# A change to a kernel

A Trainium2 kernel in Tile. Each change is traced through the code before it is run; then its result is given, and at the end why.

## The inputs

From the reference program:

~~~python
D_MODEL = 1024
BATCH = 1
SEQ = 512
DEPTH = 1
N_HEADS = 8
HEAD_DIM = 64
ATTN_WIDTH = N_HEADS * HEAD_DIM
MOBA_BLOCK = 256
MOBA_TOPK = 3
MOBA_Q_CHUNK = 64
POOL_WINDOWS = (2, 4, 8, 16)
POOL_GROUPS = len(POOL_WINDOWS)
POOL_WIDTH = D_MODEL // 2
POOL_GROUP_WIDTH = POOL_WIDTH // POOL_GROUPS
N_BRANCHES = 2
IN_WIDTH = 3 * ATTN_WIDTH + POOL_WIDTH + N_BRANCHES * D_MODEL
REL_BUCKETS = 32
REL_MAX_DIST = 128
N_EXPERT_GROUPS = 4
EXPERTS_PER_GROUP = 8
N_EXPERTS = N_EXPERT_GROUPS * EXPERTS_PER_GROUP
EXPERT_TOPK = 2
D_EXPERT = D_MODEL // 2
N_MOD = 6
EPS = 1e-6
NEG_INF = -1e30
kernel_name = "hybrid_moba_pool_hmoe_adaln_block"
_drawn_inputs = setup_inputs
def setup_inputs(seed: int = 0) -> dict:
    key = jax.random.key(seed)
    ks = jax.random.split(key, 22)
    f32 = jnp.float32
    D = D_MODEL
    PGW = POOL_GROUP_WIDTH
    def nrm(k, shape, s):
        return jax.random.normal(k, shape, f32) * s
    return {
        "x": nrm(ks[0], (BATCH, SEQ, D), 1.0),
        "c": nrm(ks[1], (BATCH, D), 1.0),
        "w_ada": nrm(ks[2], (DEPTH, D, N_MOD * D), 0.5 * D ** -0.5),
        "b_ada": nrm(ks[3], (DEPTH, N_MOD * D), 0.02),
        "norm1_g": 1.0 + nrm(ks[4], (DEPTH, D), 0.05),
        "w_in": nrm(ks[5], (DEPTH, D, IN_WIDTH), D ** -0.5),
        "b_gate": nrm(ks[6], (DEPTH, N_BRANCHES * D), 0.02),
        "rel_bias": nrm(ks[7], (REL_BUCKETS, N_HEADS), 0.5),
        "pool_w": nrm(ks[8], (DEPTH, POOL_GROUPS, PGW, PGW), PGW ** -0.5),
        "pool_scale": 1.0 + nrm(ks[9], (DEPTH, POOL_WIDTH), 0.1),
        "w_branch_attn": nrm(ks[10], (DEPTH, ATTN_WIDTH, D), ATTN_WIDTH ** -0.5),
        "w_branch_pool": nrm(ks[11], (DEPTH, POOL_WIDTH, D), POOL_WIDTH ** -0.5),
        "w_out": nrm(ks[12], (DEPTH, D, D), D ** -0.5),
        "norm2_g": 1.0 + nrm(ks[13], (DEPTH, D), 0.05),
        "w_router_group": nrm(ks[14], (DEPTH, D, N_EXPERT_GROUPS), D ** -0.5),
        "b_router_group": nrm(ks[15], (DEPTH, N_EXPERT_GROUPS), 0.01),
        "w_router_expert": nrm(ks[16], (DEPTH, D, N_EXPERTS), D ** -0.5),
        "b_router_expert": nrm(ks[17], (DEPTH, N_EXPERTS), 0.01),
        "w_expert_gate": nrm(ks[18], (DEPTH, N_EXPERTS, D, D_EXPERT), D ** -0.5),
        "w_expert_up": nrm(ks[19], (DEPTH, N_EXPERTS, D, D_EXPERT), D ** -0.5),
        "w_expert_down": nrm(ks[20], (DEPTH, N_EXPERTS, D_EXPERT, D), D_EXPERT ** -0.5),
        "norm_f_g": 1.0 + nrm(ks[21], (D,), 0.05),
    }
def setup_inputs(seed=0):
    import zlib
    import numpy as np
    out = dict(_drawn_inputs(seed))
    spreads = {}
    factors = {'b_ada': 3.203,
     'norm1_g': 4.895,
     'b_gate': 8.0,
     'rel_bias': 4.289,
     'pool_scale': 3.345,
     'norm2_g': 3.212,
     'b_router_group': 26.183,
     'b_router_expert': 8.0}
    for name, (base, spread) in spreads.items():
        noise = np.random.default_rng([zlib.crc32(name.encode()), seed]).standard_normal(out[name].shape)
        drawn = base * np.exp(spread * noise) if base else spread * noise
        out[name] = jnp.asarray(drawn.astype(out[name].dtype))
    for name, factor in factors.items():
        out[name] = (out[name] * factor).astype(out[name].dtype)
    return out
~~~

## The kernel

This version passes the check below. Parts that the changes do not touch are left out, as marked.

~~~python
import math
from contextlib import ExitStack
import numpy as np
import concourse.bass as bass
import concourse.tile as tile
from concourse import mybir
from concourse._compat import with_exitstack
F32 = mybir.dt.float32
F32R = mybir.dt.float32r
BF16 = mybir.dt.bfloat16
FP16 = mybir.dt.float16
I32 = mybir.dt.int32
U32 = mybir.dt.uint32
AF = mybir.ActivationFunctionType
ALU = mybir.AluOpType
AX = mybir.AxisListType
P = 128
S = 512
D = 1024
NT = S // P
KD = D // P
HEADS = 8
DH = 64
AW = HEADS * DH
KA = AW // P
WINDOWS = (2, 4, 8, 16)
BUCKETS = 32
MAX_DIST = 128
GROUPS = 4
PER_GROUP = 8
EXPERTS = GROUPS * PER_GROUP
DE = 512
KE = DE // P
CAP = 64
EPS = 1e-6
NEG = -1e30
PADU = 16
NR = 8 + EXPERTS
X_UP, W_UP = 1024.0, 32768.0
C_ID, C_IOTA, C_PM, C_TRI, C_RC = 0, 128, 193, 197, 325
C_W = 341
C_KEEP = 197
# ... lines 43 to 53 left out
    nf = np.maximum(n, 1).astype(np.float32)
# ... lines 55 to 70 left out
):
    nc = tc.nc
    def pool(name, side="left", **kw):
        stack = ExitStack()
        p = stack.enter_context(tc.tile_pool(name=name, side=side, reuse_waits="tile", **kw))
        return p, stack
    PS = bass.MemoryType.PSUM
    cp, cp_end = pool("cp", bufs=1)
    dp = ctx.enter_context(tc.tile_pool(name="dp", bufs=1, space=bass.MemoryType.DRAM))
    r1, r1_end = pool("r1", bufs=4)
# ... lines 81 to 83 left out
    c4, c4_end = pool("c4", bufs=5)
    ra, ra_end = pool("ra", bufs=1)
    def mid(shape, dt, name):
        return c4.tile(shape, dt, tag="c4", name=name)
    def tiny(kind, shape, dt, name):
        return tp.tile(shape, dt, tag=kind, name=name)
    x2 = x[0]
    out2 = out[0]
# ... lines 92 to 96 left out
    def psm(name):
        return ps0.tile([P, 512], F32, tag="misc", bufs=2, name=name)
    NPR = 52
    prow = ra.tile([NPR, P], F32, name="prow")
    nc.scalar.dma_start(prow[0:8, :], c[0].rearrange("(k p) -> k p", p=P))
    ct = cp.tile([P, C_KEEP], F32, name="ct")
# ... lines 103 to 109 left out
    xt = st.tile([P, NT, D], F32, name="xt")
# ... lines 111 to 113 left out
    STEPS = [(0, 1), (1, 1), (2, 1), (3, 1), (4, 2), (6, 2)]
    rings, first = [r1, r0], []
    def load0(shape, name, *parts):
        t = rings[0].tile(shape, F32, tag="r", name=name)
        rings.reverse()
        for at_, src in parts:
            nc.sync.dma_start(t[at_], src.rearrange("(k p) n -> p k n", p=P))
        return t
# ... lines 122 to 130 left out
    neghalf = cp.tile([P, 1], F32, name="neghalf")
    ones = cp.tile([P, P], BF16, name="ones")
    ident16 = cp.tile([P, P], FP16, name="ident16")
    onesf = ra.tile([P, 32], F32, name="onesf")
    cpad = ra.tile([P, KD, 32], F32, name="cpad")
    def load_cols(w, name, col, nk, n=512):
        ts = []
        for k0 in range(0, nk, 4):
            t = r1.tile([P, 4, n], F32, tag="r", name=f"{name}_{k0}")
            nc.sync.dma_start(
                t, w[k0 * P : (k0 + 4) * P, col : col + n].rearrange("(k p) n -> p k n", p=P)
            )
            ts.append(t)
        return ts
    def rstd_of(ss, name):
        ms = tiny("ms", [P, 1], F32, f"ms_{name}")
        nc.vector.tensor_scalar(ms, ss, 1.0 / D, EPS, op0=ALU.mult, op1=ALU.add)
        r = tiny("rs", [P, 1], F32, f"rs_{name}")
        nc.gpsimd.tensor_tensor(r, ms, neghalf, op=ALU.pow)
        return r
    xT = st.tile([P, KD, 512], F32, name="xT")
    sums = {}
    def x_square(i):
        sums[i] = tiny("ss", [P, 1], F32, f"ss1_{i}")
        junk = st.tile([P, D], BF16, tag="junk", name=f"junk{i}")
        nc.scalar.activation(junk, xt[:, i, :], AF.Square, accum_out=sums[i])
    def x_rstd(i):
        sums[i] = rstd_of(sums[i], f"n1_{i}")
    def x_scale(i):
        nc.vector.tensor_scalar_mul(xt[:, i, :], xt[:, i, :], sums[i])
    def x_turn(i):
        xi = xt[:, i, :]
        for h in range(2):
            tag = ("xT", "xT", "v0", "v1", "v2", "v3", "xT", "xT")[2 * i + h]
            ps = ps0.tile([P, 512], F32, tag=tag, bufs=2 if tag == "xT" else 1, name=f"xT_ps{i}_{h}")
# ... lines 166 to 172 left out
            else:
                nc.vector.tensor_copy(dst, src)
    def split(dst_h, dst_l, src, sub=nc.vector):
        nc.scalar.copy(dst_h, src)
        sub.tensor_sub(dst_l, src, dst_h.bitcast(F32))
    def mm3(ps, ah, al, bh, bl, start, stop):
        nc.tensor.matmul(ps, lhsT=ah, rhs=bh, start=start, stop=False)
        nc.tensor.matmul(ps, lhsT=ah, rhs=bl, start=False, stop=False)
        nc.tensor.matmul(ps, lhsT=al, rhs=bh, start=False, stop=stop)
    hTh = ra.tile([P, KD, 512], F32R, name="hTh")
    hTl = ra.tile([P, KD, 512], F32R, name="hTl")
    cols = ra.tile([P, 2, KD], F32, name="cols")
    ku_ps = []
    parts = {}
    def step_weights(k0, nk, wvk, ada):
        wh = mid([P, nk, 512], F32R, f"wvh{k0}")
        wl = mid([P, nk, 512], F32R, f"wvl{k0}")
        split(wh, wl, wvk[:, :, P : P + 512], nc.gpsimd if nk == 1 else nc.vector)
        kuh = st.tile([P, 2, 2, P], F32R, tag="kuh", bufs=2, name=f"kuh{k0}")
        kul = st.tile([P, 2, 2, P], F32R, tag="kul", bufs=2, name=f"kul{k0}")
        for n in range(2):
            split(kuh[:, 0:nk, n, :], kul[:, 0:nk, n, :], wvk[:, :, 640 * n : 640 * n + P], nc.gpsimd)
        parts[k0] = wh, wl, kuh, kul
    def step_sums(k0, nk, wvk, ada):
        aps, w = psm(f"ada_ps{k0}"), nk * P
        for v in range(2):
            for k in range(KD):
                g = 32 * (k % 4)
                nc.tensor.matmul(
                    aps[g : g + 32, v * w : v * w + w], lhsT=cpad[:, k, :], rhs=ada[v][:, k, :],
                    start=(k < 4), stop=(k >= KD - 4),
                )
        R = parts["R", k0] = st.tile([P, 512], F32, tag="R", bufs=2, name=f"R{k0}")
        nc.scalar.copy(R[:, 0:w], aps[:, 0:w])
        nc.vector.tensor_copy(R[:, w : 2 * w], aps[:, w : 2 * w])
    def step_cols(k0, nk, wvk, ada):
# ... lines 209 to 216 left out
        shift, scale = (cols[:, v, k0 : k0 + nk] for v in range(2))
        nc.vector.tensor_add(shift, cps[:, 0:nk], pcol[:, 36 + k0 : 36 + k0 + nk])
        nc.vector.tensor_add(scale, cps[:, nk : 2 * nk], pcol[:, 44 + k0 : 44 + k0 + nk])
        nc.vector.scalar_tensor_tensor(scale, scale, 1.0, pcol[:, 8 + k0 : 8 + k0 + nk], op0=ALU.add, op1=ALU.mult)
    def step_h(k0, nk, wvk, ada, ms=range(2)):
        for k in [k0 + m for m in ms if m < nk]:
            v = xT[:, k, :]
            nc.vector.tensor_scalar(v, v, cols[:, 1, k : k + 1], cols[:, 0, k : k + 1], op0=ALU.mult, op1=ALU.add)
            split(hTh[:, k, :], hTl[:, k, :], v)
    def step_v(k0, nk, wvk, ada, m, tiles):
        wh, wl, _, _ = parts[k0]
        k = k0 + m
        for i in tiles:
            ts_ = slice(i * P, (i + 1) * P)
            mm3(v_ps[i], hTh[:, k, ts_], hTl[:, k, ts_], wh[:, m, :], wl[:, m, :], k == 0, k == KD - 1)
    def step_ku(k0, nk, wvk, ada, m):
        _, _, kuh, kul = parts[k0]
        k = k0 + m
        for n in range(2):
            if k == 0:
                ku_ps.append(ps0.tile([P, 512], F32, tag="xT", bufs=2, name=f"ku_ps{n}"))
            mm3(ku_ps[n], kuh[:, m, n, :], kul[:, m, n, :], hTh[:, k, :], hTl[:, k, :], k == 0, k == KD - 1)
    with tc.manual_schedule(engines={getattr(mybir.EngineType, n) for n in ("PE", "Activation", "DVE", "Pool")}):
# ... lines 240 to 248 left out
        ccol = ra.tile([P, 8], F32, name="ccol")
        nc.vector.tensor_copy(ccol, pc_ps[:, 0:8])
        th = ra.tile([P, 8], F32, name="th")
        nc.scalar.activation(th, ccol, AF.Tanh, scale=0.5)
        x_rstd(1)
        nc.vector.tensor_scalar_mul(ccol, ccol, 0.5)
        cact = cp.tile([P, KD], F32, name="cact")
# ... lines 256 to 270 left out
        pcol = ra.tile([P, NPR], F32, name="pcol")
        nc.vector.tensor_copy(pcol, pc_ps[:, 0:NPR])
        x_turn(3)
        v_ps = [ps0.tile([P, 512], F32, tag=f"v{i}", name=f"v_ps{i}") for i in range(NT)]
# ... lines 275 to 293 left out
        bgh = ra.tile([P, 16], F32, name="bgh")
        nc.vector.tensor_scalar_mul(bgh, pcol[:, 16:32], 0.5)
    oneh = r0.tile([BUCKETS + 1, 640 + HEADS], F32, tag="r", name="oneh")
# ... lines 297 to 300 left out
    bias_sb = st.tile([HEADS, 640], F32, name="bias_sb")
    for c0, n in ((0, 512), (512, 128)):
# ... lines 303 to 305 left out
    bias_d = dp.tile([HEADS, 640], F32, name="bias_d")
    nc.gpsimd.dma_start(bias_d, bias_sb)
    bias_s = dp.tile([HEADS, P, 640], F32, name="bias_s")
# ... lines 309 to 314 left out
    for which, off, wb in (("p", D, w_branch_pool[0]), ("a", 0, w_branch_attn[0])):
        for cc in range(0, 8, 2):
            t = r1.tile([P, KD, 256], F32, tag="r", name=f"z{which}{cc}")
# ... lines 318 to 326 left out
    at, at_end = pool("at", side="right", bufs=1)
    yAh = ya.tile([P, 4, 512], F32R, name="yAh")
    yAl = ya.tile([P, 4, 512], F32R, name="yAl")
    vsb = at.tile([P, NT, AW], F32, name="vsb")
    qT = at.tile([P, 4, 512], F32, name="qT")
    kT = at.tile([P, 4, 512], F32, name="kT")
    yPh = at.tile([P, 4, 512], F32R, name="yPh")
    yPl = at.tile([P, 4, 512], F32R, name="yPl")
    ct1 = at.tile([P, C_W - C_KEEP], F32, name="ct1")
    pw = at.tile([P, 4, P], F32, name="pw")
    nc.sync.dma_start(ct1, consts[:, C_KEEP:])
    nc.sync.dma_start(pw, pool_w[0].rearrange("g c d -> c g d"))
    tri = cp.tile([P, P], BF16, name="tri")
# ... lines 340 to 342 left out
    def utile(name):
        return au.tile([P, PADU + S], F32, tag="u", bufs=4, name=name)
# ... lines 345 to 352 left out
    def job(name, raws, ccol, nk, rh, rl):
        place[name] = len(jobs)
        jobs.append((name, raws, ccol, nk, rh, rl))
# ... lines 356 to 365 left out
    def prep(n):
        if n >= len(jobs) or n in ready:
            return
        name, raws, ccol, nk, _, _ = jobs[n]
        if nk == KD:
            wh, wl = mid([P, nk, P], F32R, f"{name}_h"), mid([P, nk, P], F32R, f"{name}_l")
        else:
            w2 = mid([P, 2, nk, P], F32R, f"{name}_hl")
            wh, wl = w2[:, 0], w2[:, 1]
        for g in range(nk // 4):
            split(wh[:, 4 * g : 4 * g + 4, :], wl[:, 4 * g : 4 * g + 4, :], raws[g][:, :, ccol : ccol + P])
        ready[n] = wh, wl
    def proj(name):
        n = place[name]
        prep(n)
        prep(n + 1)
        wh, wl = ready[n]
        _, _, _, nk, rh, rl = jobs[n]
        ps = ps1.tile([P, 512], F32, tag="pj", bufs=3, name=f"{name}_ps")
        for k in range(nk):
            mm3(ps, wh[:, k, :], wl[:, k, :], rh[:, k, :], rl[:, k, :], k == 0, k == nk - 1)
        return ps
    def qk_proj(hp):
        nc.scalar.mul(qT[:, hp, :], proj(f"q{hp}"), -(DH ** -0.5))
        if hp < 3:
            nc.vector.tensor_copy(kT[:, hp, :], proj(f"k{hp}"))
    def attention(hp):
        bts = []
        for e in range(2):
            bt = at.tile([P, 512], F32, tag="bt", bufs=2, name=f"bt{hp}_{e}")
# ... lines 396 to 399 left out
        y_ps = ps1.tile([P, 512], F32, tag="y", name=f"y{hp}")
        for i in range(NT):
            n = (i + 1) * P
            sps = [ps1.tile([P, 512], F32, tag="sc", bufs=2, name=f"s{hp}_{i}_{e}") for e in range(2)]
            for e in range(2):
                nc.tensor.matmul(
                    sps[e][:, 0:n], lhsT=qT[64 * e : 64 * e + 64, hp, i * P : (i + 1) * P],
                    rhs=kT[64 * e : 64 * e + 64, hp, 0:n], start=True, stop=True,
                )
            pts = []
            for e in range(2):
                s = at.tile([P, 512], F32, tag="sm", bufs=3, name=f"sm{hp}_{i}_{e}")
                mn = tiny("mx", [P, 1], F32, f"mn{hp}_{i}_{e}")
                nc.vector.tensor_tensor_reduce(
                    s[:, 0:n], sps[e][:, 0:n], bts[e][:, 512 - n : 512], scale=1.0, scalar=-NEG,
                    op0=ALU.add, op1=ALU.min, accum_out=mn,
                )
                l = tiny("l", [P, 1], F32, f"l{hp}_{i}_{e}")
                nc.scalar.activation(s[:, 0:n], s[:, 0:n], AF.Exp, bias=mn, scale=-1.0, accum_out=l)
                rl = tiny("rl", [P, 1], F32, f"rl{hp}_{i}_{e}")
                nc.vector.reciprocal(rl, l)
                nc.vector.tensor_scalar_mul(s[:, 0:n], s[:, 0:n], rl)
                tps = ps1.tile([P, 512], F32, tag="tp", bufs=2, name=f"tp{hp}_{i}_{e}")
                for j in range(i + 1):
                    nc.tensor.transpose(tps[:, j * P : (j + 1) * P], s[:, j * P : (j + 1) * P], ident)
                pt = at.tile([P, 512], F32, tag="pt", bufs=2, name=f"pt{hp}_{i}_{e}")
                if e == 0:
                    nc.scalar.copy(pt[:, 0:n], tps[:, 0:n])
                else:
                    nc.vector.tensor_copy(pt[:, 0:n], tps[:, 0:n])
                pts.append(pt)
            for j in range(i + 1):
                for e in range(2):
                    nc.tensor.matmul(
                        y_ps[64 * e : 64 * e + 64, i * P : (i + 1) * P],
                        lhsT=vsb[:, j, (2 * hp + e) * DH : (2 * hp + e + 1) * DH],
                        rhs=pts[e][:, j * P : (j + 1) * P], start=(j == 0), stop=(j == i),
                    )
        split(yAh[:, hp, :], yAl[:, hp, :], y_ps)
    pooled = {}
    def pool_in(g):
        w = WINDOWS[g]
        u = u0 if g == 0 else utile(f"u{g}")
        nc.gpsimd.memset(u[:, 0:PADU], 0.0)
        if g:
            nc.scalar.copy(u[:, PADU:], proj(f"u{g}"))
        a, sh = u, 1
        while sh < w:
# ... lines 448 to 452 left out
        d = utile(f"d{g}")[:, 0:S]
        nc.vector.scalar_tensor_tensor(d, a[:, PADU:], 1.0 / w, u[:, PADU:], op0=ALU.mult, op1=ALU.subtract)
        e = tiny("de", [P, 16], F32, f"de{g}")
        nc.vector.tensor_mul(e[:, 0 : w - 1], a[:, PADU : PADU + w - 1], ct1[:, C_RC - C_KEEP : C_RC - C_KEEP + w - 1])
        nc.vector.tensor_sub(d[:, 0 : w - 1], e[:, 0 : w - 1], u[:, PADU : PADU + w - 1])
        pooled[g] = d
    def pool_out(g):
        ps = ps1.tile([P, 512], F32, tag="pj", bufs=3, name=f"pw_ps{g}")
        nc.tensor.matmul(ps, lhsT=pw[:, g, :], rhs=pooled[g], start=True, stop=True)
        sc = pcol[:, 32 + g : 33 + g]
        nc.scalar.mul(yPh[:, g, :], ps, sc)
        nc.vector.scalar_tensor_tensor(
            yPl[:, g, :], ps, sc, yPh[:, g, :].bitcast(F32), op0=ALU.mult, op1=ALU.subtract
        )
    rows_d = [dp.tile([2, D], F32, name=f"rows_d{r}") for r in range(2)]
    gacc = {}
    def ada_step(n):
        r, k, v = n // 16, n // 2 % 8, n % 2
        if n % 16 == 0:
            g = gacc[r] = ga.tile([P, 2, D], F32, tag="gacc", name=f"gacc{r}")
# ... lines 473 to 476 left out
        t = mo.tile([P, D], F32, tag="ad", bufs=2, name=f"ada2_{n}")
        c0 = (2 * r + 2 + v) * D
        nc.sync.dma_start(t, wad[k * P : (k + 1) * P, c0 : c0 + D])
        g = gacc[r][:, v, :]
        if v and k % 2:
            nc.scalar.mul(t, t, cact[:, k : k + 1])
            nc.gpsimd.tensor_add(g, g, t)
        else:
            nc.vector.scalar_tensor_tensor(g, t, cact[:, k : k + 1], g, op0=ALU.mult, op1=ALU.add)
        if n % 16 == 15:
            ps = ps1.tile([P, 512], F32, tag="y", name=f"gs_ps{r}")
            for v in range(2):
                for h in range(2):
                    j = 32 * (2 * v + h)
                    nc.tensor.matmul(
                        ps[j : j + 32, :], lhsT=onesf, rhs=gacc[r][:, v, 512 * h : 512 * h + 512], start=True, stop=True
                    )
            t = ga.tile([P, 512], F32, tag="g", bufs=3, name=f"grow{r}")
            nc.scalar.copy(t, ps)
            nc.scalar.dma_start(rows_d[r].rearrange("v (h n) -> (v h) n", h=2), t[0:P:32, :])
    def gate(which, cc):
        g = ga.tile([P, 512], F32, tag="g", bufs=3, name=f"g{which}{cc}")
        b0 = cc if which == "a" else 8 + cc
        nc.scalar.activation(g, proj(f"z{which}{cc}"), AF.Tanh, bias=bgh[:, b0 : b0 + 1], scale=0.5)
        return g
    def gated(which, cc, dst, g=None):
        g = gate(which, cc) if g is None else g
        ps = proj(f"b{which}{cc}")
        nc.vector.scalar_tensor_tensor(g if dst is None else dst, g, 1.0, ps, op0=ALU.add, op1=ALU.mult)
        return g
    def pool_gated(h):
        for q in range(4):
            gated("p", 4 * h + q, mpool[h][:, q, :], zp0 if h == q == 0 else None)
            ada_step(8 * h + 2 * q)
            ada_step(8 * h + 2 * q + 1)
# ... lines 512 to 527 left out
    au_end.close()
    mo, mo_end = pool("mo", bufs=1)
    mpool = [mo.tile([P, 4, 512], F32, name=f"mpool{h}") for h in (1, 0)][::-1]
    pool_gated(0)
    attention(3)
    pool_gated(1)
    at_end.close()
    r2, r2_end = pool("r2", side="right", bufs=3)
    r3, r3_end = pool("r3", side="right", bufs=4)
    ctx.push(r2_end)
    ctx.push(r3_end)
    ring, count = [r2, r2, r2], [0]
    def load_tile(shape, src, name):
        t = ring[count[0] % len(ring)].tile(shape, F32, tag="r", name=name)
        if isinstance(src, list):
            for e, s_ in enumerate(src):
                nc.sync.dma_start(t[:, e], s_)
            count[0] += 1
            return t
        load = nc.sync.dma_start(t, src)
        if 8 <= count[0] < 18:
            tc.keep_in_program_order(load)
        count[0] += 1
        return t
    EXPERT_W = {"g": (w_expert_gate, 4), "u": (w_expert_up, 4), "d": (w_expert_down, 2)}
    def load_part(p, nm, half, dyn=None):
        w, nk = EXPERT_W[nm]
        ts = []
        for e in range(2):
            src = w[0, 2 * p + e] if dyn is None else w[0, bass.ds(dyn * 2 + e, 1)].rearrange("a k n -> (a k) n")
            src = src[half * nk * P : (half + 1) * nk * P].rearrange("(k p) n -> p k n", p=P)
            ts.append(load_tile([P, nk, 2048 // nk], src, f"e{nm}{p}_{e}_{half}"))
        return ts
    def of_parts(get):
        return {nm: lambda k, e, nk=nk, h=[get(nm, half) for half in range(2)]: h[k // nk][e][:, k % nk] for nm, (_, nk) in EXPERT_W.items()}
    def load_last(p):
        def two(nm, k0, nk, cs, name):
            src = [EXPERT_W[nm][0][0, 2 * p + e, k0 * P : (k0 + nk) * P, cs].rearrange("(k p) n -> p k n", p=P) for e in range(2)]
            return load_tile([P, 2, nk, cs.stop - cs.start], src, name)
        first = slice(0, 512)
        ts = {nm: [two(nm, k, 2, first, f"e{nm}{p}_{k}") for k in range(0, KD if nm != "d" else KE, 2)] for nm in "gud"}
        quarters = [two("d", 0, KE, slice(c0, c0 + 256), f"ed{p}_c{c0}") for c0 in (512, 768)]
        ws = {nm: lambda k, e, t=ts[nm]: t[k // 2][:, e, k % 2] for nm in "gu"}
        ws["d"] = lambda k, e, c0: (ts["d"][k // 2][:, e, k % 2] if c0 == 0 else quarters[c0 // 256 - 2][:, e, k])
        return ws
    PARTS = [(nm, half) for nm in "gud" for half in range(2)]
    loaded = {}
    wo = {}
    def load_out(t, kk):
        wo[t, kk] = r1.tile([P, 2, D], F32, tag="r", name=f"wo{t}_{kk}")
        nc.sync.dma_start(
            wo[t, kk], w_out[0, 2 * kk * P : (2 * kk + 2) * P, :].rearrange("(k p) n -> p k n", p=P)
        )
# ... lines 581 to 586 left out
    for t in range(2):
        mixh.append(r3.tile([P, KD, 256], F32R, tag="r", name=f"mixh{t}"))
        mixl.append(r3.tile([P, KD, 256], F32R, tag="r", name=f"mixl{t}"))
    for cc in range(8):
        g = gated("a", cc, None)
        (nc.vector if cc == 7 else nc.gpsimd).tensor_add(g, g, mpool[cc // 4][:, cc % 4, :])
        for t in range(2):
            split(mixh[t][:, cc, :], mixl[t][:, cc, :], g[:, 256 * t : 256 * t + 256])
# ... lines 595 to 610 left out
    r4, r4_end = pool("r4", bufs=1)
    ctx.push(r4_end)
    c4, c4_end = pool("c4b", bufs=1)
    ctx.push(c4_end)
    ring += [r4] + [r3] * 2 + [r1] * 4 + [r5a] + [r7] * 2 + [r5] * 2 + [r4s] + [r3] * 2
    rh, rh_end = pool("rh", bufs=1)
    ctx.push(rh_end)
    acc = rh.tile([P, NT, D], F32, name="acc")
    attn = [rh.tile([P, D], F32, tag="h2", bufs=NT, name=f"attn{i}") for i in range(NT)]
    h2 = []
    g1row = rh.tile([P, D], F32, tag="grow", name="g1row")
    ou, ou_end = pool("ou", bufs=1)
    oh0 = ou.tile([P, NT, P], FP16, name="oh0")
    Wt, Wt1 = (ou.tile([P, NT, EXPERTS], F32, name=f"Wt{n}") for n in range(2))
    for i in range(NT):
        nc.sync.dma_start(acc[:, i, :], x2[i * P : (i + 1) * P, :])
    nc.sync.dma_start(g1row, rows_d[0][0:1].broadcast_to([P, D]))
    g0.append(load_tile([P, 4, DE], w_expert_gate[0, 1, 512:1024].rearrange("(k p) n -> p k n", p=P), "eg0_1_1"))
    loaded[0, "g", 0], loaded[0, "g", 1] = g0[0:2], g0[2:4]
    for half in range(2):
# ... lines 631 to 635 left out
    def psj(name):
        return pj.tile([P, 512], F32, tag="pj", name=name)
    def psa(name):
        return pa.tile([P, 512], F32, tag="pa", name=name)
    def accv(i):
        return acc[:, i, :]
    wr = ou.tile([P, KD, NR], F32, name="wr")
    nc.gpsimd.memset(wr[:, :, 4:8], 0.0)
    nc.sync.dma_start(wr[:, :, 0:4], w_router_group[0].rearrange("(k p) e -> p k e", p=P))
    nc.sync.dma_start(wr[:, :, 8:NR], w_router_expert[0].rearrange("(k p) e -> p k e", p=P))
    rbias = ou.tile([P, NR], F32, name="rbias")
    nc.gpsimd.memset(rbias[:, 4:8], NEG)
    nc.sync.dma_start(rbias[:, 0:4], b_router_group.broadcast_to([P, 4]))
    nc.sync.dma_start(rbias[:, 8:NR], b_router_expert.broadcast_to([P, EXPERTS]))
    lg = ou.tile([P, NT, NR], F32, name="lg")
    def rt(shape, dt, name):
        return ou.tile(shape, dt, name=name)
# ... lines 653 to 662 left out
    ss2 = cp.tile([P, NT, 2], F32, name="ss2")
    def out_begin(t):
        alloc = psa if t == 0 else psj
        return [[alloc(f"o_ps{t}_{i}_{h}") for h in range(2)] for i in range(2)]
    def out_split(t, k):
        p = (c4, r5a, r5, r5, r4s)[(8 * t + k) % 5]
        if p is c4:
            wh, wl = c4.tile([P, D], F32R, tag="X", name=f"woh{t}_{k}"), c4.tile([P, D], F32R, tag="Y", name=f"wol{t}_{k}")
        else:
            w2 = p.tile([P, 2, D], F32R, tag="r", name=f"wohl{t}_{k}")
            wh, wl = w2[:, 0], w2[:, 1]
        split(wh, wl, wo[t, k // 2][:, k % 2, :])
        return wh, wl
    def out_tile(t, k, pss, i, wh, wl):
        a, b = mixh[t][:, k, i * P : (i + 1) * P], mixl[t][:, k, i * P : (i + 1) * P]
        for h in range(2):
            cs = slice(512 * h, 512 * h + 512)
            mm3(pss[i][h], a, b, wh[:, cs], wl[:, cs], k == 0, k == KD - 1)
    halves, AHEAD = {}, 3
    def out_ahead(n):
        if n < 2 * KD and n not in halves:
            halves[n] = out_split(n // KD, n % KD)
    def out_step(t, k, pss, tiles=(0, 1)):
        for n in range(AHEAD + 1):
            out_ahead(8 * t + k + n)
        for i in tiles:
            out_tile(t, k, pss, i, *halves[8 * t + k])
    posm = cp.tile([P, NT, EXPERTS], F32, name="posm")
    def residual(i, pss):
        for h in range(2):
            cs = slice(512 * h, 512 * h + 512)
            nc.vector.tensor_mul(attn[i][:, cs], pss[h], g1row[:, cs])
        for h in range(2):
            cs = slice(512 * h, 512 * h + 512)
            (nc.gpsimd if i < 3 else nc.vector).tensor_add(
                accv(i)[:, cs], accv(i)[:, cs], attn[i][:, cs]
            )
    def router(i):
        h2Ts = []
        for h in range(2):
# ... lines 703 to 707 left out
            h2T = tu.tile([P, 4, P], F32, tag="h2T", name=f"h2T_{i}_{h}")
# ... lines 709 to 719 left out
        ps = psa(f"lg_ps{i}")
# ... lines 721 to 727 left out
        ms = tiny("ms", [P, 1], F32, f"ms2_{i}")
# ... lines 729 to 732 left out
        nc.gpsimd.tensor_tensor(r, ms, neghalf, op=ALU.pow)
# ... lines 734 to 754 left out
    def normed(i):
        h2.append(rh.tile([P, 2, D], FP16, tag="h2", bufs=NT, name=f"h2_{i}"))
        for h in range(2):
            cs = slice(512 * h, 512 * h + 512)
            nc.scalar.activation(h2[i][:, 0, cs], accv(i)[:, cs], AF.Copy, scale=rstd2[i])
            nc.vector.scalar_tensor_tensor(
                h2[i][:, 1, cs], accv(i)[:, cs], rstd2[i], h2[i][:, 0, cs], op0=ALU.mult, op1=ALU.subtract
            )
# ... lines 763 to 775 left out
    def affine(dst, src, k):
        a, b = a2col[:, k : k + 1], s2col[:, k : k + 1]
        if k % 2:
            nc.vector.tensor_scalar(dst, src, a, b, op0=ALU.mult, op1=ALU.add)
        else:
            nc.scalar.activation(dst, src, AF.Identity, bias=b, scale=a)
    def gather_part(p, ps, i, oh, ks):
        for k in ks:
            for a in range(2):
                nc.tensor.matmul(
                    ps[:, (k % 4) * P : (k % 4 + 1) * P], lhsT=h2[i][:, a, k * P : (k + 1) * P], rhs=oh[:, i, :],
                    start=(i == a == 0 and k == ks[0]), stop=(i == NT - 1 and a == 1 and k == ks[-1]),
                )
# ... lines 789 to 792 left out
    r24 = tu.tile([24, P], F32, tag="h2T", name="r24")
    nc.gpsimd.dma_start(r24[0:8, :], rows_d[1][0].rearrange("(k p) -> k p", p=P))
    nc.gpsimd.dma_start(r24[8:16, :], norm2_g[0].rearrange("(k p) -> k p", p=P))
    nc.gpsimd.dma_start(r24[16:24, :], rows_d[0][1].rearrange("(k p) -> k p", p=P))
    ps = psj("r24_ps")
    nc.tensor.transpose(ps[:, 0:24], r24, ident[0:24, 0:24])
    col24 = cp.tile([P, 24], F32, name="col24")
    nc.vector.tensor_copy(col24, ps[:, 0:24])
    a2col = cp.tile([P, KD], F32, name="a2col")
    nc.vector.tensor_scalar(a2col, col24[:, 0:8], 1.0, 1.0 / X_UP, op0=ALU.add, op1=ALU.mult)
    nc.vector.tensor_mul(a2col, a2col, col24[:, 8:16])
    s2col = col24[:, 16:24]
    s2b = [tu.tile([P, 4, P], F32, tag="h2T", name=f"s2b{h}") for h in range(2)]
    for h in range(2):
        nc.gpsimd.tensor_copy(s2b[h], s2col[:, 4 * h : 4 * h + 4].unsqueeze(2).broadcast_to([P, 4, P]))
    ps = psj("rb_ps")
    for k in range(KD):
        nc.tensor.matmul(ps[:, 0:NR], lhsT=s2b[k // 4][:, k % 4, :], rhs=wr[:, k, :], start=(k == 0), stop=(k == KD - 1))
    nc.vector.tensor_add(rbias, rbias, ps[:, 0:NR])
    nc.vector.tensor_tensor(wr, wr, a2col.unsqueeze(2).broadcast_to([P, KD, NR]), op=ALU.mult)
    for k in (KD - 2, KD - 1):
        out_step(0, k, pss[0])
    pss.append(out_begin(1))
    pos_ps = psa("pos_ps")[:, 0 : NT * EXPERTS].rearrange("p (i e) -> p i e", i=NT)
    lgs = {}
    out_step(1, 0, pss[1])
# ... lines 819 to 827 left out
    norm2(1, lgs[1])
    if True:
        out_step(1, 4, pss[1])
    normed(1)
# ... lines 832 to 837 left out
    def one_hot0(i):
        one_hot(posm[:, i : i + 1, 0:2], oh0[:, i : i + 1])
# ... lines 840 to 853 left out
    g2row = rh.tile([P, D], F32, tag="grow", name="g2row")
    nc.gpsimd.dma_start(g2row, rows_d[1][1:2].broadcast_to([P, D]))
    def gather_x(p, pm, oh):
        XT = c4.tile([P, KD, P], F32, tag="X", name=f"XT{p}")
        pss = [psa(f"XT_ps{p}_{h}") for h in range(2)]
        if p == 0:
            for i in range(NT):
                for h in range(2):
                    gather_part(p, pss[h], i, oh, range(4 * h, 4 * h + 4))
        else:
            one_hot(pm, oh)
        for h in range(2):
            if p != 0:
                for i in range(NT):
                    gather_part(p, pss[h], i, oh, range(4 * h, 4 * h + 4))
            for q in range(4):
                affine(XT[:, 4 * h + q, :], pss[h][:, q * P : (q + 1) * P], 4 * h + q)
        return XT
    def gather_w(p, oh, wsl):
        ps = psa(f"w_ps{p}")
        for i in range(NT):
            nc.tensor.matmul(
                ps[:, 0:4], lhsT=oh[i], rhs=wsl[:, i], start=(i == 0), stop=(i == NT - 1)
            )
        sw4 = tiny("sw4", [P, 4], F32, f"sw4_{p}")
        nc.vector.tensor_mul(sw4, ps[:, 0:4], ct[:, C_PM : C_PM + 4])
        sw = tiny("sw", [P, 1], F32, f"sw_{p}")
        nc.vector.tensor_reduce(sw, sw4, axis=AX.X, op=ALU.add)
        ps = psa(f"ohT_ps{p}")
        for i in range(NT):
            nc.tensor.matmul(ps[:, i * P : (i + 1) * P], lhsT=oh[i], rhs=ident16, start=True, stop=True)
        return sw, ps
    def gather_t(p, ps):
        ohT = ex.tile([P, S], F32R, tag="ohT", bufs=2, name=f"ohT{p}")
        nc.scalar.copy(ohT, ps)
        return ohT
    def gather(p, pm, wsl):
        oh = ex.tile([P, NT, P], FP16, tag="oh", name=f"oh{p}")
        XT = gather_x(p, pm, oh)
        sw, ps = gather_w(p, [oh[:, i, :] for i in range(NT)], wsl)
        return XT, gather_t(p, ps), sw
    def hidden(p, ws, XT):
        pss = []
        for nm in ("g", "u"):
            ps = psj(f"{nm}_ps{p}")
            for k in range(KD):
                for e in range(2):
                    nc.tensor.matmul(
                        ps[64 * e : 64 * e + 64, :], lhsT=XT[:, k, 64 * e : 64 * e + 64],
                        rhs=ws[nm](k, e), start=(k == 0), stop=(k == KD - 1),
                    )
            pss.append(ps)
        H = c4.tile([P, DE], F32, tag="Y", name=f"H{p}")
        nc.scalar.activation(H, pss[0], AF.Silu)
        nc.vector.tensor_mul(H, H, pss[1])
        return H
    def down(p, ws, H, sw):
        ps = psj(f"HT_ps{p}")
        for q in range(KE):
            nc.tensor.transpose(ps[:, q * P : (q + 1) * P], H[:, q * P : (q + 1) * P], ident)
        HT = ex.tile([P, KE, P], F32, tag="HT", name=f"HT{p}")
        nc.scalar.copy(HT, ps.rearrange("p (q t) -> p q t", q=KE))
        pieces = [(0, 512), (512, 256), (768, 256)] if p == NP - 1 else [(0, 512), (512, 512)]
        for n, (c0, w) in enumerate(pieces):
            ps = psj(f"y_ps{p}_{n}")[:, 0:w]
            for k in range(KE):
                for e in range(2):
                    rhs = ws["d"](k, e, c0) if p == NP - 1 else ws["d"](k, e)[:, c0 : c0 + w]
                    nc.tensor.matmul(
                        ps[64 * e : 64 * e + 64, :], lhsT=HT[:, k, 64 * e : 64 * e + 64],
                        rhs=rhs, start=(k == 0), stop=(k == KE - 1),
                    )
            cs = slice(c0, c0 + w)
            nc.vector.scalar_tensor_tensor(ps, ps, sw, g2row[:, cs], op0=ALU.mult, op1=ALU.mult)
            Y = c4.tile([P, 2, 512], F32R, tag="Y", name=f"Y{p}_{n}")[:, :, 0:w]
            split(Y[:, 0], Y[:, 1], ps)
            yield n, cs, Y
    def combine(p, ohT, Ys, nf=None):
        for n, cs, Y in Ys:
            for i in range(NT):
                ps = psa(f"c_ps{p}_{i}_{n}")[:, 0 : cs.stop - cs.start]
                nc.tensor.matmul(ps, lhsT=ohT[:, i * P : (i + 1) * P], rhs=Y[:, 0], start=True, stop=False)
                nc.tensor.matmul(ps, lhsT=ohT[:, i * P : (i + 1) * P], rhs=Y[:, 1], start=False, stop=True)
                nc.vector.tensor_add(accv(i)[:, cs], accv(i)[:, cs], ps)
                if nf is not None:
                    square(i, n, cs, p, nf)
    ssf = cp.tile([P, NT, 3], F32, name="ssf")
    os_ = {}
    def square(i, n, cs, p, nf):
        if n == 0:
            os_[i] = r1.tile([P, D], F32, tag="r", name=f"of{p}_{i}")
            nc.gpsimd.tensor_mul(os_[i][:, 0:512], accv(i)[:, 0:512], nf[:, 0:512])
        junk = ex.tile([P, 512], F32, tag="HT", name=f"junk{p}_{i}_{n}")
        nc.scalar.activation(junk[:, 0 : cs.stop - cs.start], accv(i)[:, cs], AF.Square, accum_out=ssf[:, i, n : n + 1])
    def load_norm_f(p):
        return load_tile([P, D], norm_f_g.unsqueeze(0).broadcast_to([P, D]), f"nf{p}")
    def final(p, nf):
        for i in range(NT):
            ms = tiny("ms", [P, 1], F32, f"msf{p}_{i}")
            nc.vector.tensor_reduce(ms, ssf[:, i, :], axis=AX.X, op=ALU.add)
            nc.vector.tensor_scalar(ms, ms, 1.0 / D, EPS, op0=ALU.mult, op1=ALU.add)
            r = tiny("rs", [P, 1], F32, f"rsf{p}_{i}")
            nc.gpsimd.tensor_tensor(r, ms, neghalf, op=ALU.pow)
            o = os_[i]
            nc.scalar.activation(o[:, 0:512], o[:, 0:512], AF.Copy, scale=r)
            nc.vector.scalar_tensor_tensor(o[:, 512:], accv(i)[:, 512:], r, nf[:, 512:], op0=ALU.mult, op1=ALU.mult)
            nc.sync.dma_start(out2[i * P : (i + 1) * P, :], o)
    NP = EXPERTS // 2
    XT = gather_x(0, None, oh0)
    ws = of_parts(lambda nm, half: loaded.pop((0, nm, half)))
    H = hidden(0, ws, XT)
    ge = lg[:, :, 0:4]
    nc.vector.tensor_sub(ge, ge, g8[:, :, 0:1].broadcast_to([P, NT, 4]))
    nc.scalar.activation(ge, ge, AF.Exp)
    nc.vector.tensor_reduce(gs, ge, axis=AX.X, op=ALU.add)
    nc.vector.tensor_sub(d21, e8[:, :, 1], e8[:, :, 0])
    nc.scalar.activation(d21, d21, AF.Exp)
    nc.vector.reciprocal(gs, gs)
    nc.vector.tensor_scalar_add(den, d21, 1.0)
# ... lines 973 to 980 left out
    W2 = cp.tile([P, NT, 2, EXPERTS], FP16, name="W2")
    nc.gpsimd.tensor_copy(W2[:, :, 0], Wt)
    nc.gpsimd.tensor_sub(W2[:, :, 1], Wt, W2[:, :, 0])
    tot_ps = psa("tot_ps")
    for i in range(NT):
        nc.tensor.matmul(tot_ps[:, 0:EXPERTS], lhsT=ones, rhs=Mb[:, i, :], start=(i == 0), stop=(i == NT - 1))
    nc.vector.tensor_reduce(cmax, tot_ps[:, 0:EXPERTS], axis=AX.X, op=ALU.max)
    nc.vector.tensor_scalar(
        step_, iota[:, 1 : 1 + nmore], float(cap), cmax, op0=ALU.mult, op1=ALU.is_lt
    )
    nc.vector.tensor_reduce(rounds, step_, axis=AX.X, op=ALU.add)
    rounds_i = cp.tile([P, 1], I32, name="rounds_i")
    nc.vector.tensor_copy(rounds_i, rounds)
    sw, ps = gather_w(0, [oh0[:, i, :] for i in range(NT)], W2[:, :, :, 0:2])
    tu_end.close()
    ou_end.close()
    ex, ex_end = pool("ex", bufs=1)
    ctx.push(ex_end)
    r6, r6_end = pool("r6", bufs=1)
    ctx.push(r6_end)
    ring.append(r6)
    for nm, half in PARTS[3:]:
        loaded[1, nm, half] = load_part(1, nm, half)
    gats = [(XT, gather_t(0, ps), sw)]
    for p in range(NP):
        if p + 2 == NP:
            nf = load_norm_f(NP)
        if 0 < p < NP - 1:
            for nm, half in PARTS:
                if p + 2 < NP:
                    loaded[p + 1, nm, half] = load_part(p + 1, nm, half)
            if p + 2 == NP:
                ws_last = load_last(p + 1)
        XT, ohT, sw = gats[p]
        last = p + 1 == NP
        if p:
            ws = ws_last if last else of_parts(lambda nm, half: loaded.pop((p, nm, half)))
            H = hidden(p, ws, XT)
        if p < NP - 1:
            gats.append(gather(p + 1, posm[:, :, 2 * p + 2 : 2 * p + 4], W2[:, :, :, 2 * p + 2 : 2 * p + 4]))
        combine(p, ohT, down(p, ws, H, sw), nf if last else None)
    final(NP, nf)
    rv = nc.values_load(rounds_i[0:1, 0:1], min_val=0, max_val=nmore)
    with tc.If(rv > 0):
        pm_d = dp.tile([P, NP, NT, 2], F32, name="pm_d")
        wt_d = dp.tile([P, NP, NT, 2, 2], FP16, name="wt_d")
        wt_r = ex.tile([P, NP, NT, 2, 2], FP16, tag="HT", name="wt_r")
        for i in range(NT):
            nc.vector.tensor_copy(wt_r[:, :, i], W2[:, i].rearrange("p a (q e) -> p q a e", e=2))
        nc.sync.dma_start(wt_d, wt_r)
        with tc.For_i(0, rv, 1):
            nc.vector.tensor_scalar_add(posm, posm, -float(cap))
            pm_r = ex.tile([P, NP, NT, 2], F32, tag="HT", name="pm_r")
            nc.vector.tensor_copy(pm_r, posm.rearrange("p i (q e) -> p q i e", e=2))
            nc.sync.dma_start(pm_d, pm_r)
            with tc.For_i(0, NP, 1) as q:
                pm = tiny("pm", [P, 1, NT, 2], F32, "pm")
                nc.sync.dma_start(pm, pm_d[:, bass.ds(q, 1)])
                wsl = tiny("wsl", [P, 1, NT, 2, 2], FP16, "wsl")
                nc.sync.dma_start(wsl, wt_d[:, bass.ds(q, 1)])
                ws = of_parts(lambda nm, half: load_part("x", nm, half, dyn=q))
                XT, ohT, sw = gather("x", pm[:, 0], wsl[:, 0])
                H = hidden("x", ws, XT)
                combine("x", ohT, down("x", ws, H, sw))
        nf = load_norm_f("x")
        for n, c0, w in ((0, 0, 512), (1, 512, 256), (2, 768, 256)):
            for i in range(NT):
                square(i, n, slice(c0, c0 + w), "x", nf)
        final("x", nf)
_INS = [
    "x", "c", "w_ada", "b_ada", "norm1_g", "w_in", "b_gate", "rel_bias", "pool_w", "pool_scale",
    "w_branch_attn", "w_branch_pool", "w_out", "norm2_g", "w_router_group", "b_router_group",
    "w_router_expert", "b_router_expert", "w_expert_gate", "w_expert_up", "w_expert_down", "norm_f_g",
]
_OUTS = [((1, S, D), "float32")]
def kernel(**inputs):
    import concourse.bacc as _bacc
    from concourse.bass_utils import run_bass_kernel_spmd as _run
    nc = _bacc.Bacc("TRN2", target_bir_lowering=False, num_devices=1)
    arrays, args = {}, []
    table, oneh = constants()
    given = [(n, inputs[n]) for n in _INS] + [("consts", table), ("onehot", oneh)]
    for name, a in given:
        a = np.ascontiguousarray(a)
        arrays[f"in_{name}_dram"] = a
        args.append(nc.dram_tensor(f"in_{name}_dram", a.shape, mybir.dt.from_np(a.dtype), kind="ExternalInput").ap())
    for i, (shape, dtype) in enumerate(_OUTS):
        dt = mybir.dt.from_np(np.dtype(dtype))
        args.append(nc.dram_tensor(f"out_{i}_dram", shape, dt, kind="ExternalOutput").ap())
    with tile.TileContext(nc, schedule_with_timeline_sim=True) as tc:
        block_kernel(tc, *args)
    r = _run(nc, [arrays], core_ids=[0])
    got = tuple(r.results[0][f"out_{i}_dram"] for i in range(len(_OUTS)))
    return got[0]
~~~

## The check

Each version is built for the chip and then run in the instruction-level simulator with its race detector on. The run must end, and the outputs must be finite and agree with the reference within bounds. A version can fail by a data race, a semaphore race, a deadlock, NaN or inf, wrong values, a read of memory that it has not written, or a refusal by the build. The simulator fills memory that was never written with NaN and refuses most reads of bytes that still belong to an earlier tile. Tile gives a tile its slot at its first write; tiles of one tag take their slots in the order in which the code first writes them, while other ready work may be reordered; a deadlock over slots is found when the kernel is built.

## Change 1, to the kernel above

~~~diff
--- before.py
+++ after.py
@@ -537,8 +537,10 @@
     ctx.push(r2_end)
     ctx.push(r3_end)
     ring, count = [r2, r2, r2], [0]
+    def ring_tile(shape, name):
+        return ring[count[0] % len(ring)].tile(shape, F32, tag="r", name=name)
     def load_tile(shape, src, name):
-        t = ring[count[0] % len(ring)].tile(shape, F32, tag="r", name=name)
+        t = ring_tile(shape, name)
         if isinstance(src, list):
             for e, s_ in enumerate(src):
                 nc.sync.dma_start(t[:, e], s_)
@@ -907,57 +909,115 @@
         nc.scalar.activation(H, pss[0], AF.Silu)
         nc.vector.tensor_mul(H, H, pss[1])
         return H
-    def down(p, ws, H, sw):
+    def turn_h(p, H):
         ps = psj(f"HT_ps{p}")
         for q in range(KE):
             nc.tensor.transpose(ps[:, q * P : (q + 1) * P], H[:, q * P : (q + 1) * P], ident)
         HT = ex.tile([P, KE, P], F32, tag="HT", name=f"HT{p}")
         nc.scalar.copy(HT, ps.rearrange("p (q t) -> p q t", q=KE))
-        pieces = [(0, 512), (512, 256), (768, 256)] if p == NP - 1 else [(0, 512), (512, 512)]
-        for n, (c0, w) in enumerate(pieces):
-            ps = psj(f"y_ps{p}_{n}")[:, 0:w]
-            for k in range(KE):
-                for e in range(2):
-                    rhs = ws["d"](k, e, c0) if p == NP - 1 else ws["d"](k, e)[:, c0 : c0 + w]
-                    nc.tensor.matmul(
-                        ps[64 * e : 64 * e + 64, :], lhsT=HT[:, k, 64 * e : 64 * e + 64],
-                        rhs=rhs, start=(k == 0), stop=(k == KE - 1),
-                    )
-            cs = slice(c0, c0 + w)
-            nc.vector.scalar_tensor_tensor(ps, ps, sw, g2row[:, cs], op0=ALU.mult, op1=ALU.mult)
-            Y = c4.tile([P, 2, 512], F32R, tag="Y", name=f"Y{p}_{n}")[:, :, 0:w]
+        return HT
+    def down(p, n, HT, rhs, w):
+        ps = psj(f"y_ps{p}_{n}")[:, 0:w]
+        for k in range(KE):
+            for e in range(2):
+                nc.tensor.matmul(
+                    ps[64 * e : 64 * e + 64, :], lhsT=HT[:, k, 64 * e : 64 * e + 64],
+                    rhs=rhs(k, e), start=(k == 0), stop=(k == KE - 1),
+                )
+        return ps
+    def scaled(ps, sw, cs):
+        nc.vector.scalar_tensor_tensor(ps, ps, sw, g2row[:, cs], op0=ALU.mult, op1=ALU.mult)
+    def back(p, n, i, ohT, Y):
+        ps = psa(f"c_ps{p}_{i}_{n}")[:, 0 : Y.shape[2]]
+        for a in range(2):
+            nc.tensor.matmul(ps, lhsT=ohT[:, i * P : (i + 1) * P], rhs=Y[:, a], start=(a == 0), stop=(a == 1))
+        return ps
+    def add(i, cs, ps):
+        nc.vector.tensor_add(accv(i)[:, cs], accv(i)[:, cs], ps)
+    def down_combine(p, ws, H, ohT, sw):
+        HT = turn_h(p, H)
+        for n in range(2):
+            cs = slice(512 * n, 512 * n + 512)
+            ps = down(p, n, HT, lambda k, e: ws["d"](k, e)[:, cs], 512)
+            scaled(ps, sw, cs)
+            Y = c4.tile([P, 2, 512], F32R, tag="Y", name=f"Y{p}_{n}")
             split(Y[:, 0], Y[:, 1], ps)
-            yield n, cs, Y
-    def combine(p, ohT, Ys, nf=None):
-        for n, cs, Y in Ys:
             for i in range(NT):
-                ps = psa(f"c_ps{p}_{i}_{n}")[:, 0 : cs.stop - cs.start]
-                nc.tensor.matmul(ps, lhsT=ohT[:, i * P : (i + 1) * P], rhs=Y[:, 0], start=True, stop=False)
-                nc.tensor.matmul(ps, lhsT=ohT[:, i * P : (i + 1) * P], rhs=Y[:, 1], start=False, stop=True)
-                nc.vector.tensor_add(accv(i)[:, cs], accv(i)[:, cs], ps)
-                if nf is not None:
-                    square(i, n, cs, p, nf)
-    ssf = cp.tile([P, NT, 3], F32, name="ssf")
+                add(i, cs, back(p, n, i, ohT, Y))
+    ssf = cp.tile([P, NT, 2], F32, name="ssf")
+    msf = cp.tile([P, NT], F32, name="msf")
     os_ = {}
-    def square(i, n, cs, p, nf):
-        if n == 0:
-            os_[i] = r1.tile([P, D], F32, tag="r", name=f"of{p}_{i}")
-            nc.gpsimd.tensor_mul(os_[i][:, 0:512], accv(i)[:, 0:512], nf[:, 0:512])
-        junk = ex.tile([P, 512], F32, tag="HT", name=f"junk{p}_{i}_{n}")
-        nc.scalar.activation(junk[:, 0 : cs.stop - cs.start], accv(i)[:, cs], AF.Square, accum_out=ssf[:, i, n : n + 1])
+    def gain(i, p, nf):
+        os_[i] = ring_tile([P, D], f"of{p}_{i}")
+        count[0] += 1
+        nc.gpsimd.tensor_mul(os_[i][:, 0:512], accv(i)[:, 0:512], nf[:, 0:512])
+    def square(i, h, junk):
+        nc.scalar.activation(junk, accv(i)[:, 512 * h : 512 * h + 512], AF.Square, accum_out=ssf[:, i, h : h + 1])
+    def mean0(i):
+        nc.vector.tensor_scalar(msf[:, i : i + 1], ssf[:, i, 0:1], 1.0 / D, EPS, op0=ALU.mult, op1=ALU.add)
     def load_norm_f(p):
         return load_tile([P, D], norm_f_g.unsqueeze(0).broadcast_to([P, D]), f"nf{p}")
-    def final(p, nf):
-        for i in range(NT):
-            ms = tiny("ms", [P, 1], F32, f"msf{p}_{i}")
-            nc.vector.tensor_reduce(ms, ssf[:, i, :], axis=AX.X, op=ALU.add)
-            nc.vector.tensor_scalar(ms, ms, 1.0 / D, EPS, op0=ALU.mult, op1=ALU.add)
-            r = tiny("rs", [P, 1], F32, f"rsf{p}_{i}")
-            nc.gpsimd.tensor_tensor(r, ms, neghalf, op=ALU.pow)
-            o = os_[i]
-            nc.scalar.activation(o[:, 0:512], o[:, 0:512], AF.Copy, scale=r)
-            nc.vector.scalar_tensor_tensor(o[:, 512:], accv(i)[:, 512:], r, nf[:, 512:], op0=ALU.mult, op1=ALU.mult)
-            nc.sync.dma_start(out2[i * P : (i + 1) * P, :], o)
+    def final(i, p, nf):
+        ms = tiny("ms", [P, 1], F32, f"msf{p}_{i}")
+        nc.vector.scalar_tensor_tensor(ms, ssf[:, i, 1:2], 1.0 / D, msf[:, i : i + 1], op0=ALU.mult, op1=ALU.add)
+        r = tiny("rs", [P, 1], F32, f"rsf{p}_{i}")
+        nc.gpsimd.tensor_tensor(r, ms, neghalf, op=ALU.pow)
+        o = os_[i]
+        nc.scalar.activation(o[:, 0:512], o[:, 0:512], AF.Copy, scale=r)
+        nc.vector.scalar_tensor_tensor(o[:, 512:], accv(i)[:, 512:], r, nf[:, 512:], op0=ALU.mult, op1=ALU.mult)
+        nc.sync.dma_start(out2[i * P : (i + 1) * P, :], o)
+    def last_pair(p, ws, H, ohT, sw, nf):
+        cols_ = (slice(0, 512), slice(512, 768), slice(768, 1024))
+        junk = c4.tile([P, 2, 512], F32, tag="X", name="junk")
+        junk = [junk[:, n] for n in range(2)]
+        HT = turn_h(p, H)
+        t = ring[count[0] % len(ring)].tile([P, 4, 512], F32R, tag="r", name=f"Y{p}_12")
+        count[0] += 1
+        Ys = [c4.tile([P, 2, 512], F32R, tag="Y", name=f"Y{p}_0"), t[:, 0:2, 0:256], t[:, 2:4, 0:256]]
+        def y(n):
+            return down(p, n, HT, lambda k, e: ws["d"](k, e, cols_[n].start), cols_[n].stop - cols_[n].start)
+        def copy(n, ps):
+            nc.scalar.copy(Ys[n][:, 0], ps)
+        def sub(n, ps):
+            nc.vector.tensor_sub(Ys[n][:, 1], ps, Ys[n][:, 0].bitcast(F32))
+        def backs(n):
+            return [back(p, n, i, ohT, Ys[n]) for i in range(NT)]
+        with tc.manual_schedule(engines={getattr(mybir.EngineType, n) for n in ("PE", "Activation", "DVE", "Pool")}):
+            y0 = y(0)
+            scaled(y0, sw, cols_[0])
+            copy(0, y0)
+            sub(0, y0)
+            y1 = y(1)
+            scaled(y1, sw, cols_[1])
+            copy(1, y1)
+            c0 = backs(0)
+            add(0, cols_[0], c0[0])
+            sub(1, y1)
+            gain(0, p, nf)
+            square(0, 0, junk[0])
+            for i in range(1, NT):
+                add(i, cols_[0], c0[i])
+                gain(i, p, nf)
+                if i < 3:
+                    square(i, 0, junk[i % 2])
+            y2 = y(2)
+            scaled(y2, sw, cols_[2])
+            copy(2, y2)
+            square(3, 0, junk[1])
+            c1 = backs(1)
+            add(0, cols_[1], c1[0])
+            add(1, cols_[1], c1[1])
+            sub(2, y2)
+            add(2, cols_[1], c1[2])
+            add(3, cols_[1], c1[3])
+            for i in range(NT):
+                mean0(i)
+            c2 = backs(2)
+            for i in range(NT):
+                add(i, cols_[2], c2[i])
+                square(i, 1, junk[i % 2])
+            for i in range(NT):
+                final(i, p, nf)
     NP = EXPERTS // 2
     XT = gather_x(0, None, oh0)
     ws = of_parts(lambda nm, half: loaded.pop((0, nm, half)))
@@ -1018,8 +1078,10 @@
             H = hidden(p, ws, XT)
         if p < NP - 1:
             gats.append(gather(p + 1, posm[:, :, 2 * p + 2 : 2 * p + 4], W2[:, :, :, 2 * p + 2 : 2 * p + 4]))
-        combine(p, ohT, down(p, ws, H, sw), nf if last else None)
-    final(NP, nf)
+        if last:
+            last_pair(p, ws, H, ohT, sw, nf)
+        else:
+            down_combine(p, ws, H, ohT, sw)
     rv = nc.values_load(rounds_i[0:1, 0:1], min_val=0, max_val=nmore)
     with tc.If(rv > 0):
         pm_d = dp.tile([P, NP, NT, 2], F32, name="pm_d")
@@ -1041,12 +1103,14 @@
                 ws = of_parts(lambda nm, half: load_part("x", nm, half, dyn=q))
                 XT, ohT, sw = gather("x", pm[:, 0], wsl[:, 0])
                 H = hidden("x", ws, XT)
-                combine("x", ohT, down("x", ws, H, sw))
+                down_combine("x", ws, H, ohT, sw)
         nf = load_norm_f("x")
-        for n, c0, w in ((0, 0, 512), (1, 512, 256), (2, 768, 256)):
-            for i in range(NT):
-                square(i, n, slice(c0, c0 + w), "x", nf)
-        final("x", nf)
+        for i in range(NT):
+            for h in range(2):
+                square(i, h, ex.tile([P, 512], F32, tag="HT", name=f"junkx{i}_{h}"))
+            mean0(i)
+            gain(i, "x", nf)
+            final(i, "x", nf)
 _INS = [
     "x", "c", "w_ada", "b_ada", "norm1_g", "w_in", "b_gate", "rel_bias", "pool_w", "pool_scale",
     "w_branch_attn", "w_branch_pool", "w_out", "norm2_g", "w_router_group", "b_router_group",
~~~

### Trace

1. Hunks in order.
   - `ring_tile` is factored out of `load_tile`; the pool and tag `"r"` are unchanged.
   - `down`/`combine` become `turn_h`, `down`, `scaled`, `back`, `add` and `down_combine`, using tags `pj`, `pa`, `HT` and `Y`.
   - `ssf` goes from `[P, NT, 3]` to `[P, NT, 2]`, and `msf` `[P, NT]` is new in `cp`.
   - `gain` takes the output tile from the ring instead of `r1`.
   - `square`, `mean0` and `final` are regrouped.
   - `last_pair` is new: a manual schedule over PE, Activation, DVE and Pool, with junk in tag `X`, Y0 in tag `Y`, and Y1 and Y2 in one ring tile.
   - The call sites are the pair loop and the `If` tail.

2. `ring_tile` reads `count[0]`, and `load_tile` increments it afterwards as before. The list branch also increments once. Nothing differs for loads.

3. `down_combine`, for n=0 and n=1: `cs` is 0:512, then 512:1024. The lambda reads `cs` while `down` runs in the same trip, so late binding does no harm. `back` uses `Y.shape[2]` = 512, with start at a=0 and stop at a=1. Each `add` directly follows its `back`, as before. The arithmetic is that of the removed generator for pairs 0 to 14.

4. Are the last pair's weight slices right? `cols_` starts are 0, 512 and 768. `ws["d"](k, e, 0)` gives `ts["d"][k // 2][:, e, k % 2]`, 512 wide. 512 gives `quarters[0]` and 768 gives `quarters[1]`, each 256 wide. Output widths are 512, 256, 256, so shapes match. Each matmul writes at most one bank. The e halves cover partitions 0–63 and 64–127, which are different quadrants, so one half's start does not clear the other's written-bits.

5. Ring slots: which older tiles do Y and the four `of` tiles displace?
   - The ring length is 3 + (1+2+4+1+2+2+1+2) = 18, plus r6 = 19.
   - Let nf take position c, loaded at p=14. `load_last` makes 4+4+2 tiles and 2 quarters: c+1 to c+12. Y takes c+13, and the gains take c+14 to c+17.
   - Minus 19, these are c-6 to c-2, among the 12 parts of pair 14 loaded at p=13 (c-12 to c-1): c-6 and c-5 are u1, c-4 and c-3 are d0, c-2 is d1.
   - Their last readers are the PE matmuls of pair 14, which need nothing from pair 15's output. nf at c and all of `load_last` stay untouched.
   - Pool multiplicities for r1 (4), r2 (3) and r3 (4) equal their buffer counts.
   - Bytes: Y `[P, 4, 512]` of 4-byte elements is 8192 per partition, the size of `[P, 4, 512]` weight parts; an `of` tile is 4096. The slots do not grow.

6. Could tags `X` and `Y`, one buffer each in `c4b`, deadlock? XT15 holds `X` until `hidden(15)` finishes on PE. Junk is first written by `square(0, 0)`, and PE has passed `hidden` by then because `y0` depends on H. H15 holds `Y` until the transposes in `turn_h`; `copy(0, y0)` first writes Y0 and follows those transposes through HT and y0. Only one Y0 is requested from tag `Y`. Junk is 2×512×4 = 4096 bytes, equal to XT's 8×128×4. No cycle arises on either tag.

7. PSUM slots. `out_begin(0)` keeps four `psa` tiles accumulating together, and `out_begin(1)` keeps four `psj` tiles, so each pool has at least four. In `last_pair` the `pj` order is g, u, HT, y0, y1, y2. y1 needs g's slot, freed after Silu; y2 needs u's, freed after the H multiply. In `pa`, c0 uses four, c1 needs the c0 slots, and c2 needs the c1 slots.

8. Manual order by hand.
   - PE: y0, y1, c0 (4), y2, c1 (4), c2 (4).
   - ACT: copy0, copy1, sq(0,0), sq(1,0), sq(2,0), copy2, sq(3,0), then sq(i,1), then the final copies.
   - DVE: scaled0, sub0, scaled1, add c0[0], sub1, add c0[1..3], scaled2, add c1[0], add c1[1], sub2, add c1[2], add c1[3], mean0 ×4, add c2[0..3], finals.
   - Pool: gain 0..3, then four pows.

   The waits:
   - c0 needs copy0 and sub0. Both precede add c0[0], and DVE's scaled1 needs only y1, which PE issues before c0.
   - sub1 needs copy1, which needs scaled1. copy1 precedes the squares.
   - c1 needs sub1 and the c0 adds. All precede scaled2 on DVE, which needs y2, ahead of c1 on PE.
   - copy2 sits behind sq(2,0), which needs add c0[2], before scaled2.
   - sub2 needs copy2, which needs only scaled2.
   - c2 needs sub2 and the c1 adds, none of which waits on c2.
   - mean0(3) needs sq(3,0), behind copy2. That is satisfied earlier than c2.

   Every edge points forward in the written order, so the suspected cycle is absent.

9. Finals: DVE for tile i writes ms, Pool takes the power, ACT scales the first half, DVE scales the second, SP stores. Even with one slot for `ms` and `rs`, ms of i+1 needs only pow i, and r of i+1 needs only the ACT and DVE reads of i. All are earlier in their queues.

10. Is the normalisation the same? `square(i, 0)` sums columns 0:512 after the c0 add. `square(i, 1)` sums 512:1024 and follows both the cols_[1] and cols_[2] adds of tile i. `mean0` gives ss0/D + EPS, and `final` adds ss1/D. That is the old sum, with EPS once. `ssf[:, i, h]` and `msf[:, i]` are written before being read, for all four i. `gain(i)` reads 0:512 after `add(i, cols_[0], …)`; later adds touch 512 upward only.

11. Operand legality. `scaled` reads one PSUM tensor plus g2row in SBUF. `sub` reads PSUM plus SBUF. The Trainium skill's PSUM page says a VectorE instruction may take at most one tensor input from PSUM, and both obey it. `gain` on Pool reads only SBUF (acc, nf), and the pow operands are SBUF. PSUM writes by DVE stay fp32. Bank sharing between engines is ordered by data: copy and sub both read y, and on one bank two reading engines would collide, but sub also needs copy's result, so the reads follow each other.

12. Same-engine hazards: junk[0] is rewritten by ACT at sq(2,0) and never read. ms is read by Pool through a tracked dependency. Tile emits these waits, since no access here is hidden from it.

13. `If` tail: x parts take c+18 to c+29, nf c+30, `of` c+31 to c+34, mapping back to tiles finished before the `If` or by its earlier lines. Junk uses tag `HT` with one buffer, released after each square. `mean0`, `gain` and `final` run per i after both squares; the new `msf` values overwrite the old ones. `os_` is rebound before each read.

14. Space: `ssf` shrinks 48 to 32 bytes and `msf` adds 16; the other tags keep their sizes. Lines of the `pa` and `pj` definitions are left out, but step 7 bounds their counts.

15. Weighing: no fault was found. The riskiest new access is the ring tile holding Y1 and Y2 together with the `gain` tiles in slots of pair 14's weights, closed by the 19-long ring and `count[0] += 1`. The next is the fixed engine order, closed by the forward-only edges of step 8. What remains is an unseen pool definition or builder check. The forecast is that the version runs to the end with matching values.

Verdict before the run: it passes the check (chance of passing: 87 in 100).

### Result

The version passed the check.

## Why change 1 passed

A near version deadlocked:

~~~text
DeadlockException: Deadlock detected!
Tile junk_6786 (needed by I-6841, InstActivation from kernel.py::955) is waiting for a slot of tag 'r' of pool 'r4' (bufs=1); all of that tag's slots are held by junk_6785.
Tile of15_3_6847 (needed by I-6848, InstTensorTensor from kernel.py::953) is waiting for a slot of tag 'r' of pool 'r1' (bufs=4); all of that tag's slots are held by nf16_6515, of15_0_6835, of15_1_6839, of15_2_6843.
If the tiles on a line above must be live at the same time, raise bufs= for their tag or give some of them another tag.
  line 1138, in kernel: with tile.TileContext(nc, schedule_with_timeline_sim=True) as tc:
~~~

From that version to this one:

~~~diff
--- before.py
+++ after.py
@@ -969,14 +969,10 @@
     def last_pair(p, ws, H, ohT, sw, nf):
         cols_ = (slice(0, 512), slice(512, 768), slice(768, 1024))
-        junk = [ring_tile([P, 2, 512], "junk")[:, n] for n in range(2)]
+        junk = c4.tile([P, 2, 512], F32, tag="X", name="junk")
+        junk = [junk[:, n] for n in range(2)]
+        HT = turn_h(p, H)
+        t = ring[count[0] % len(ring)].tile([P, 4, 512], F32R, tag="r", name=f"Y{p}_12")
         count[0] += 1
-        Ys = []
-        for n, cs in enumerate(cols_):
-            w = cs.stop - cs.start
-            if n < 2:
-                t = ring[count[0] % len(ring)].tile([P, 4, 512], F32R, tag="r", name=f"Y{p}_{n}")
-                count[0] += 1
-            Ys.append(t[:, 0:2, 0:w] if n < 2 else t[:, 2:4, 0:w])
-        HT = turn_h(p, H)
+        Ys = [c4.tile([P, 2, 512], F32R, tag="Y", name=f"Y{p}_0"), t[:, 0:2, 0:256], t[:, 2:4, 0:256]]
         def y(n):
             return down(p, n, HT, lambda k, e: ws["d"](k, e, cols_[n].start), cols_[n].stop - cols_[n].start)
~~~

The easiest break is ring reuse in `last_pair`. In the code, `load_last` takes 12 ring positions after nf at c; the passing version then takes one for Y1/Y2 (c+13) and `gain` four (c+14 to c+17). That is 18 positions, c to c+17, in a 19-long ring, so nf's slot is not reused while live.

The near version took three positions: one count step for junk and two for Ys. Its `of` tiles fell on c+16 to c+19. The message puts nf16 and of15_0 to of15_2 in r1 (bufs=4), with of15_3 waiting. Position c+19 is nf's own, and `gain(3)` reads nf while writing of15_3, so nf cannot be released first.

Its first line is a separate fault: `[ring_tile(...)[:, n] for n in range(2)]` makes two tiles without moving the count, both in r4 (bufs=1). In the passing code `square(2, 0, junk[0])` follows `square(1, 0, junk[1])`; the diff leaves that order unchanged, so in the near version it keeps the first junk live when the second needs the slot. Here one c4 tile gives both views.

The deciding rule, from code and message: a tile waits for a slot until its older holders are done. Any chip effect of the near version is nil: no program was built.

The trace in hindsight. The forecast was right. Step 5 decided it: its count of 19 positions, nf at c and `gain` at c+14 to c+17 recounts correctly and leaves nf untouched. Step 6 covers the other near fault: one junk tile in tag `X`, first written after XT15's last read. Step 7 assumes slot reuse by g and u although the printed lines give only a minimum of four; steps 7 and 14 admit or rest on left-out pool definitions. The pass settles, for the checked run, the open doubts about pool space and builder checks. Whether the `If` tail of step 13 ran is not shown.

To carry over. When a change takes output or scratch tiles from a shared ring of pools, count positions from the oldest tile still read to the newest written, and check that each tile made advances the counter. A tile whose producer reads a tile that holds a slot of its tag deadlocks at build if the tag's other slots cannot come free first.
